# A change to a kernel

A Trainium2 kernel in Tile. Each change is traced through the code before it is run; then its result is given, and at the end why.

## The inputs

From the reference program:

~~~python
D_MODEL = 1024
BATCH = 1
SEQ = 256
DEPTH = 2
HEAD_DIM = 64
A_Q_HEADS = 8
A_KV_HEADS = 2
A_BLOCK = 128
WINDOW = 128
ROPE_THETA = 10000.0
B_HEADS = 8
GRID_W = 64
NA_MAX_KH = 8
NA_KW = 16
NA_QBLOCK_W = 16
NA_SPAN_W = 2 * NA_KW
A_Q_DIM = A_Q_HEADS * HEAD_DIM
A_KV_DIM = A_KV_HEADS * HEAD_DIM
B_DIM = B_HEADS * HEAD_DIM
ATTN_IN = A_Q_DIM + 2 * A_KV_DIM + 3 * B_DIM
ATTN_OUT = A_Q_DIM + B_DIM
SSM_D_INNER = 2 * D_MODEL
SSM_HEAD_DIM = 64
SSM_HEADS = SSM_D_INNER // SSM_HEAD_DIM
SSM_GROUPS = 8
SSM_STATE = 128
SSM_CONV = 5
SSM_CHUNK = 128
SSM_CONV_DIM = SSM_D_INNER + 2 * SSM_GROUPS * SSM_STATE
SSM_IN = SSM_D_INNER + SSM_CONV_DIM + 2 * SSM_HEADS
D_FF = 4 * D_MODEL
DN_ALPHA = (2 * DEPTH) ** 0.25
DN_BETA = (8 * DEPTH) ** -0.25
LN_EPS = 1e-5
RMS_EPS = 1e-5
NEG_INF = -1e30
N_ATTN_LAYERS = (DEPTH + 1) // 2
N_SSM_LAYERS = DEPTH // 2
MIX_WIDTH = D_MODEL
CONV_CH = MIX_WIDTH // 2
CONV_GROUPS = 8
CONV_K = 31
DIFF_WIDTH = MIX_WIDTH - CONV_CH
D_FF_2 = 2816
def setup_inputs(seed=0):
    out = dict(first_inputs(seed))
    for name, value in second_inputs(seed + 1).items():
        if name != "x":
            out[name + "_2"] = value
    return out
def setup_inputs(seed=0):
    import zlib
    import numpy as np
    out = dict(_drawn_inputs(seed))
    spreads = {}
    factors = {'attn_sink': 8.0,
     'attn_rpb': 8.0,
     'ssm_conv_b': 4.026,
     'ssm_D': 4.839,
     'ffn1_norm_2': 4.919,
     'mix_norm_2': 2.914,
     'conv_norm_2': 20.475,
     'q_norm_2': 6.886,
     'k_norm_2': 7.37,
     'lambda_q2_2': 6.746,
     'lambda_k2_2': 3.6,
     'subln_norm_2': 18.095,
     'ffn2_norm_2': 6.152,
     'conv_b_2': 5.845,
     'lambda_q1_2': 5.435}
    for name, (base, spread) in spreads.items():
        noise = np.random.default_rng([zlib.crc32(name.encode()), seed]).standard_normal(out[name].shape)
        drawn = base * np.exp(spread * noise) if base else spread * noise
        out[name] = __import__('jax').numpy.asarray(drawn.astype(out[name].dtype))
    for name, factor in factors.items():
        out[name] = (out[name] * factor).astype(out[name].dtype)
    return out
~~~

## The kernel

This version passes the check below. Parts that the changes do not touch are left out, as marked.

~~~python
import math
from contextlib import ExitStack
import numpy as np
import concourse.bass as bass
import concourse.tile as tile
from concourse import mybir
F32 = mybir.dt.float32
F32R = mybir.dt.float32r
AF = mybir.ActivationFunctionType
ALU = mybir.AluOpType
AX = mybir.AxisListType
PSUM = bass.MemoryType.PSUM
DRAM = bass.MemoryType.DRAM
T = 256
DM = 1024
KM = DM // 128
ALPHA = float(4 ** 0.25)
NEG = -1e30
DFF = 4096
DFF2 = 2816
ATTN_SCALE = 0.125
def dap(ap, offset, dims):
    return bass.AP(tensor=ap.tensor, offset=ap.offset + offset, ap=[list(d) for d in dims])
def row_bcast(ap, offset, n, parts=128):
    return dap(ap, offset, [[0, parts], [1, n]])
class Net:
    def __init__(self, tc, ctx, I, out):
        self.tc, self.nc, self.I, self.out = tc, tc.nc, I, out
        self.ctx = ctx
        pool = lambda **k: ctx.enter_context(tc.tile_pool(**k))
        self.const = pool(name="const", bufs=1)
        self.wst = pool(name="wst", bufs=3)
        self.wring = pool(name="wring", bufs=6)
        self.xp = pool(name="xp", bufs=1)
        self.hid = pool(name="hid", bufs=3)
        self.gv = pool(name="gv", bufs=3)
        self.sm = pool(name="sm", bufs=24)
        self.dram = pool(name="dram", bufs=1, space=DRAM)
        self.ps_acc = pool(name="ps_acc", bufs=4, space=PSUM)
        self.ps_up = pool(name="ps_up", bufs=2, space=PSUM)
        self.ps_tr = pool(name="ps_tr", bufs=2, space=PSUM)
        nc = self.nc
        self.ident = self.const.tile([128, 128], F32, name="ident")
        nc.gpsimd.dma_start(out=self.ident, in_=I["c_ident"])
        self.ones = self.const.tile([128, 128], F32, name="ones")
        nc.gpsimd.memset(self.ones, 1.0)
        self.neghalf = self.const.tile([128, 16], F32, name="neghalf")
        nc.gpsimd.memset(self.neghalf, -0.5)
        self.X = self.xp.tile([128, 2, DM], F32, name="X")
        self.xh = self.xp.tile([128, KM, T], F32R, name="xh")
        self.xl = self.xp.tile([128, KM, T], F32R, name="xl")
    def unit(self, srcs, a):
        nc = self.nc
        st = self.wst.tile([128, 2048], F32, tag="st", name="st")
# ... lines 55 to 61 left out
        half = a // 2
        res = []
        for i in range(2):
            h = self.wring.tile([128, 1024], F32R, tag="wh", name="wh")
            l = self.wring.tile([128, 1024], F32R, tag="wl", name="wl")
            hv = h[:, 0:half * b].rearrange("p (a b) -> p a b", a=half)
            lv = l[:, 0:half * b].rearrange("p (a b) -> p a b", a=half)
            s = v[:, i * half:(i + 1) * half, :]
            nc.scalar.copy(hv, s)
            nc.vector.tensor_tensor(lv, s, hv.bitcast(F32), op=ALU.subtract)
            for k in range(half):
                res.append((hv[:, k, :], lv[:, k, :]))
        return res
    def up_weights(self, segs):
        n = sum(w for _, _, w in segs)
        a = 8 if n <= 256 else 4
        ks = []
        for k0 in range(0, KM, a):
            srcs = [W[k0 * 128:(k0 + a) * 128, c:c + w].rearrange("(k p) c -> p k c", p=128) for W, c, w in segs]
            ks.append((k0, a, srcs))
        return n, ks
    def mm3(self, out, xh, xl, wh, wl, start, stop):
        mm = self.nc.tensor.matmul
        mm(out, xh, wh, start=start, stop=False)
        mm(out, xh, wl, start=False, stop=False)
        mm(out, xl, wh, start=False, stop=stop)
    def up(self, segs, t_outer=False, pool=None, tag="up"):
        n, ks = self.up_weights(segs)
        pool = pool or self.ps_up
        ps = [pool.tile([128, 512], F32, tag=tag, name=f"up{t}") for t in range(2)]
        def do(k, w, t):
            sl = slice(t * 128, (t + 1) * 128)
            self.mm3(ps[t][:, 0:n], self.xh[:, k, sl], self.xl[:, k, sl], w[0], w[1], k == 0, k == KM - 1)
        if t_outer:
            wk = []
            for k0, a, srcs in ks:
                wk += self.unit(srcs, a)
            for t in range(2):
                for k in range(KM):
                    do(k, wk[k], t)
        else:
            for k0, a, srcs in ks:
                for i, w in enumerate(self.unit(srcs, a)):
                    for t in range(2):
                        do(k0 + i, w, t)
        return ps
    def down_weights(self, W, k0):
        return self.unit([W[k0 * 128:(k0 + 2) * 128, :].rearrange("(k p) c -> p k c", p=128)], 2)
    def down_mm(self, acc, h, k, w, t, start, stop):
        sl = slice(t * 128, (t + 1) * 128)
        hh, hl = h[0][:, k, sl], h[1][:, k, sl]
        mm = self.nc.tensor.matmul
        c0, c1 = slice(0, 512), slice(512, 1024)
        mm(acc[t][0], hh, w[0][:, c0], start=start, stop=False)
        mm(acc[t][0], hh, w[1][:, c0], start=False, stop=False)
        mm(acc[t][1], hh, w[0][:, c1], start=start, stop=False)
        mm(acc[t][1], hh, w[1][:, c1], start=False, stop=False)
        mm(acc[t][0], hl, w[0][:, c0], start=False, stop=stop)
        mm(acc[t][1], hl, w[0][:, c1], start=False, stop=stop)
    def new_acc(self):
        return [[self.ps_acc.tile([128, 512], F32, tag="acc", name=f"acc{t}{c}") for c in range(2)] for t in range(2)]
    def down(self, acc, items, W, first, tail=None):
        for i in range(0, len(items), 2):
            ws = self.down_weights(W, items[i][2])
            for (h, k, wk), w in zip(items[i:i + 2], ws):
                for t in range(2):
                    self.down_mm(acc, h, k, w, t, first, False)
                first = False
    def down_tail(self, acc, items, W, first, finish):
        ws = []
        for i in range(0, len(items), 2):
            ws += self.down_weights(W, items[i][2])
        for t in range(2):
            for j, ((h, k, wk), w) in enumerate(zip(items, ws)):
                self.down_mm(acc, h, k, w, t, first and j == 0, j == len(items) - 1)
            finish(t)
    def split_T(self, src, n, dh, dl):
        nc = self.nc
        ps = self.ps_tr.tile([128, 512], F32, tag="tr", name="tr")
        for i in range(n):
            nc.tensor.transpose(ps[:, i * 128:(i + 1) * 128], src[:, i * 128:(i + 1) * 128], self.ident)
        v = ps[:, 0:n * 128].rearrange("p (a b) -> p a b", a=n)
        nc.scalar.copy(dh, v)
        nc.vector.tensor_tensor(dl, v, dh.bitcast(F32), op=ALU.subtract)
    def new_hid(self):
        hh = self.hid.tile([128, 4, T], F32R, tag="hh", name="hh")
        hl = self.hid.tile([128, 4, T], F32R, tag="hl", name="hl")
        return hh, hl
    def split_hid(self, h, src, n, t, k0=0):
        sl = slice(t * 128, (t + 1) * 128)
        self.split_T(src, n, h[0][:, k0:k0 + n, sl], h[1][:, k0:k0 + n, sl])
    def split_x(self, src, t, c):
        sl = slice(t * 128, (t + 1) * 128)
        self.split_T(src, 4, self.xh[:, 4 * c:4 * c + 4, sl], self.xl[:, 4 * c:4 * c + 4, sl])
    def load_row(self, ap, offset, n=DM, tag="g"):
        t = self.gv.tile([128, n], F32, tag=tag, name="gv")
        self.nc.gpsimd.dma_start(out=t, in_=row_bcast(ap, offset, n))
        return t
    def rsqrt(self, dst, src, eps):
        self.nc.vector.tensor_scalar(dst, src, eps, None, op0=ALU.add)
        self.pow_neg_half(dst)
    def pow_neg_half(self, dst):
        n = dst.shape[1]
        self.nc.gpsimd.tensor_tensor(dst, dst, self.neghalf[:, 0:n], op=ALU.pow)
    def post_ln(self, acc, g, b, transpose=True):
        nc = self.nc
        def finish(t):
            X = self.X
            st = self.sm.tile([128, 2, 6], F32, tag="tiny", name="bst")
            mv = self.sm.tile([128, 2], F32, tag="tiny", name="mv")
            rs = self.sm.tile([128, 1], F32, tag="tiny", name="rs")
            hv = [slice(0, 512), slice(512, 1024)]
            for c in range(2):
                nc.vector.scalar_tensor_tensor(X[:, t, hv[c]], X[:, t, hv[c]], ALPHA, acc[t][c], op0=ALU.mult, op1=ALU.add)
                nc.vector.bn_stats(st[:, c, :], X[:, t, hv[c]])
            nc.vector.bn_aggr(mv, st)
            self.rsqrt(rs, mv[:, 1:2], 1e-5)
            for c in range(2):
                x = X[:, t, hv[c]]
                nc.vector.scalar_tensor_tensor(x, x, mv[:, 0:1], g[:, hv[c]], op0=ALU.subtract, op1=ALU.mult)
                nc.vector.scalar_tensor_tensor(x, x, rs, b[:, hv[c]], op0=ALU.mult, op1=ALU.add)
                if transpose:
                    self.split_x(x, t, c)
        return finish
    def rms(self, t, g):
        nc = self.nc
        X = self.X
        ss = self.sm.tile([128, 2], F32, tag="tiny", name="ss")
        rs = self.sm.tile([128, 1], F32, tag="tiny", name="rs")
        for c in range(2):
            jk = self.sm.tile([128, 512], F32, tag="hn", bufs=2, name="jk")
            nc.scalar.activation(jk, X[:, t, c * 512:(c + 1) * 512], AF.Square, scale=1.0 / 32.0, accum_out=ss[:, c:c + 1])
        nc.vector.tensor_scalar(rs, ss[:, 0:1], ss[:, 1:2], 1e-6, op0=ALU.add, op1=ALU.add)
        self.pow_neg_half(rs)
        for c in range(2):
            sl = slice(c * 512, (c + 1) * 512)
            h = self.sm.tile([128, 512], F32, tag="hn", bufs=2, name="hn")
            nc.vector.scalar_tensor_tensor(h, X[:, t, sl], rs, g[:, sl], op0=ALU.mult, op1=ALU.mult)
            self.split_x(h, t, c)
    def residual_rms(self, acc, g, scale):
        nc = self.nc
        def finish(t):
            for c in range(2):
                x = self.X[:, t, c * 512:(c + 1) * 512]
                nc.vector.scalar_tensor_tensor(x, acc[t][c], scale, x, op0=ALU.mult, op1=ALU.add)
                if g is None:
                    self.nc.sync.dma_start(
                        out=self.out[0, t * 128:(t + 1) * 128, c * 512:(c + 1) * 512], in_=x)
            if g is not None:
                self.rms(t, g)
        return finish
    def mlp(self, W1, W2, finish_of):
        nc = self.nc
        NJ = DFF // 512
        acc = None
        hs = []
        with self.tc.tile_pool(name="mlp", bufs=2) as tp:
            for j in range(NJ):
                ps = self.up([(W1, j * 512, 512)], t_outer=(j == 0))
                h = self.new_hid()
                hs.append(h)
                for t in range(2):
                    r = tp.tile([128, 512], F32, tag="r", name="r")
                    s = tp.tile([128, 512], F32, tag="s", name="s")
# ... lines 226 to 228 left out
                if j == 0:
                    acc = self.new_acc()
                else:
                    self.down(acc, [(hs[j - 1], k, 4 * (j - 1) + k) for k in range(4)], W2, j == 1)
            self.down_tail(acc, [(hs[-1], k, 4 * (NJ - 1) + k) for k in range(4)], W2, False, finish_of(acc))
    def swiglu(self, Wg, Wu, Wd, finish_of):
        nc = self.nc
        chunks = [(c, min(512, DFF2 - c)) for c in range(0, DFF2, 512)]
        pend = []
        acc = None
        first = True
        with self.tc.tile_pool(name="ffn", bufs=2) as tp:
            for j, (c0, n) in enumerate(chunks):
                m = n // 128
                pg = self.up([(Wg, c0, n)], t_outer=(j == 0))
                sg = []
                for t in range(2):
                    s = tp.tile([128, 512], F32, tag=f"sg{t}", name="sg")
                    nc.scalar.activation(s[:, 0:n], pg[t][:, 0:n], AF.Silu)
                    sg.append(s)
                if pend:
                    self.down(acc, pend[:2], Wd, first)
                    first = False
                    pend = pend[2:]
                pu = self.up([(Wu, c0, n)])
                h = self.new_hid()
                for t in range(2):
                    s = sg[t][:, 0:n]
                    nc.vector.tensor_tensor(s, s, pu[t][:, 0:n], op=ALU.mult)
                    self.split_hid(h, s, m, t)
                if acc is None:
                    acc = self.new_acc()
                items = [(h, k, c0 // 128 + k) for k in range(m)]
# ... lines 262 to 268 left out
    def attn_prep(self, ap):
        nc, I = self.nc, self.I
        c = {}
        c["cos"] = ap.tile([128, 2, 32], F32, name="cos")
        c["sin"] = ap.tile([128, 2, 32], F32, name="sin")
        nc.gpsimd.dma_start(out=c["cos"], in_=I["c_cos"].rearrange("(t p) d -> p t d", p=128))
        nc.gpsimd.dma_start(out=c["sin"], in_=I["c_sin"].rearrange("(t p) d -> p t d", p=128))
        c["band"] = ap.tile([128, 2, T], F32, name="band")
        nc.gpsimd.dma_start(out=c["band"], in_=I["c_band"].rearrange("(t p) d -> p t d", p=128))
        c["sink"] = ap.tile([128, 8], F32, name="sink")
        nc.gpsimd.dma_start(out=c["sink"], in_=row_bcast(I["attn_sink"], 0, 8))
        c["nsink"] = ap.tile([128, 8], F32, name="nsink")
        nc.vector.tensor_scalar(c["nsink"], c["sink"], -1.0, None, op0=ALU.mult)
        n = 8 * 15 * 31
        sk = self.dram.tile([64, n], F32, name="rpb_skew")
        nc.gpsimd.dma_start(out=sk, in_=row_bcast(I["attn_rpb"], 0, n, 64))
        bt = ap.tile([128, 8, 6, 64], F32, name="rpb_bt")
# ... lines 286 to 291 left out
        nm = ap.tile([128, 64], F32, name="na_mask")
# ... lines 293 to 297 left out
    def transposes(self, dst, src, n, eng):
        nc = self.nc
        ps = self.ps_tr.tile([128, 512], F32, tag="tr", name="tr")
        for i in range(n):
            nc.tensor.transpose(ps[:, i * 128:(i + 1) * 128], src[:, i * 128:(i + 1) * 128], self.ident)
        eng(dst, ps[:, 0:n * 128].rearrange("p (a b) -> p a b", a=n))
    def rope(self, ap, c, ps, nh, t, outs):
# ... lines 305 to 308 left out
        m1 = ap.tile([128, nh, 2, 32], F32, tag="m1", bufs=1, name="m1")
        m2 = ap.tile([128, nh, 2, 32], F32, tag="m2", bufs=1, name="m2")
# ... lines 311 to 317 left out
    def softmax_pair(self, ap, t, a, j, q, k, bias, nmx, sums, nsink):
        nc = self.nc
        ps = self.ps_acc.tile([128, 2, T], F32, tag="acc", name="sc")
# ... lines 321 to 323 left out
        s = ap.tile([128, 2, T], F32, tag="s", bufs=3, name="s")
        nc.vector.scalar_tensor_tensor(s, ps, ATTN_SCALE, bias, op0=ALU.mult, op1=ALU.add)
        h2 = slice(4 * a + j, 4 * a + j + 3, 2)
        mx = self.sm.tile([128, 2], F32, tag="tiny", name="mx")
# ... lines 328 to 335 left out
        pt = ap.tile([128, 2, 2, 128], F32, tag="pt", bufs=8, name="pt")
# ... lines 337 to 339 left out
    def attn(self, finish_of):
        nc, I = self.nc, self.I
        W, Wo = I["attn_w_in"][0], I["attn_w_out"][0]
        with self.tc.tile_pool(name="attn", bufs=1) as ap:
            c = self.attn_prep(ap)
            qT = [ap.tile([128, 4, T], F32, name=f"qT{i}") for i in range(2)]
            kA = ap.tile([128, 2, T], F32, name="kA")
            kB = ap.tile([128, 4, T], F32, name="kB")
            vA = ap.tile([128, 2, 128], F32, name="vA")
            vB = ap.tile([128, 2, 512], F32, name="vB")
            def nat(name="nat"):
                return ap.tile([128, 512], F32, tag="nat", bufs=2, name=name)
# ... lines 352 to 363 left out
            def heads(t, part):
                nmx = self.sm.tile([128, 8], F32, tag="tiny", name="nmx")
                sums = self.sm.tile([128, 8], F32, tag="tiny", name="sums")
# ... lines 367 to 379 left out
                if part == 0:
                    es = self.sm.tile([128, 8], F32, tag="tiny", name="es")
# ... lines 382 to 384 left out
                rd = self.sm.tile([128, 8], F32, tag="tiny", name="rd")
                nc.vector.reciprocal(rd, sums)
                return pts, rd
            def pv(t, part, pts, rd, h, pool, tag):
                po = pool.tile([128, 8, 64], F32, tag=tag, name="po")
                for hd in range(8):
                    for kt in range(2):
                        v = vA[:, kt, (hd // 4) * 64:(hd // 4) * 64 + 64] if part == 0 else vB[:, kt, hd * 64:hd * 64 + 64]
                        nc.tensor.matmul(po[:, hd], pts[hd][:, kt], v, start=kt == 0, stop=kt == 1)
                on = nat("on")
                nc.vector.tensor_tensor(on.rearrange("p (h d) -> p h d", h=8), po,
                                        rd.unsqueeze(2).to_broadcast([128, 8, 64]), op=ALU.mult)
                self.split_hid(h, on, 4, t)
# ... lines 398 to 416 left out
    def ssm_prep(self, sp):
        nc, I = self.nc, self.I
        c = {}
        tri = sp.tile([128, 2, 128], F32, name="tri")
        nc.gpsimd.dma_start(out=tri, in_=I["c_tri"].rearrange("d p l -> p d l"))
        c["tri"] = tri
        for nm, src in (("dtb", "ssm_dt_bias"), ("an", "ssm_A_log")):
            c[nm] = sp.tile([128, 64], F32, name=nm)
            nc.gpsimd.dma_start(out=c[nm], in_=row_bcast(I[src], 0, 64))
        nc.scalar.activation(c["an"], c["an"], AF.Exp)
        c["D"] = sp.tile([128, 32], F32, name="Dsk")
        nc.gpsimd.dma_start(out=c["D"], in_=row_bcast(I["ssm_D"], 0, 32))
        cw = sp.tile([128, 32, 6], F32, name="scw")
        for q in range(4):
            n = sp.tile([6, 1024], F32, tag="ar", bufs=3, name="scwn")
# ... lines 432 to 434 left out
            ps = self.ps_tr.tile([128, 512], F32, tag="tr", name="scps")
# ... lines 436 to 440 left out
    def ssm_dt(self, sp, c, ps, off):
        nc = self.nc
        dt = sp.tile([128, 2, 64], F32, name="dt")
        c["dt"] = dt
        tmp = lambda nm: sp.tile([128, 128], F32, tag="E", bufs=5, name=nm)
# ... lines 446 to 460 left out
        a = sp.tile([128, 2, 64], F32, name="adt")
        nc.vector.scalar_tensor_tensor(a, dt, -1.0, c["an"].unsqueeze(1).to_broadcast([128, 2, 64]),
                                       op0=ALU.mult, op1=ALU.mult)
        aT = self.ps_tr.tile([64, 2, 2, 128], F32, tag="tr", name="aT")
# ... lines 465 to 467 left out
        ar = sp.tile([64, 2, 128], F32, name="arow64")
        nc.vector.tensor_copy(ar[0:32], aT[0:32, 0])
        nc.vector.tensor_copy(ar[32:64], aT[32:64, 1])
        c["adram"] = self.dram.tile([64, T], F32, name="a_rows")
        nc.gpsimd.dma_start(out=c["adram"], in_=ar.rearrange("h t l -> h (t l)"))
        ac = self.ps_tr.tile([128, 4, 64], F32, tag="tr", name="acps")
# ... lines 474 to 476 left out
        acol = sp.tile([128, 4, 64], F32, name="acol")
        nc.scalar.copy(acol, ac)
        xc = sp.tile([128, 64], F32, name="xcol")
# ... lines 480 to 483 left out
    def ssm_conv(self, sp, c, nats, col, ct, out):
        nc = self.nc
        ps = self.ps_tr.tile([128, 2, T], F32, tag="tr", name="cvps")
# ... lines 487 to 489 left out
        x = sp.tile([128, 2, T], F32, tag="cin", bufs=2, name="cin")
# ... lines 491 to 500 left out
    def ssm(self, finish_of):
        nc, I = self.nc, self.I
        W, Wo = I["ssm_w_in"][0], I["ssm_w_out"][0]
        with self.tc.tile_pool(name="ssm", bufs=1) as sp:
# ... lines 505 to 507 left out
            def nats_of(ps, n):
                r = []
                for t in range(2):
                    x = sp.tile([128, 512], F32, tag=f"nat{t}", bufs=1, name="nat")
                    nc.scalar.copy(x[:, 0:n], ps[t][:, 0:n])
                    r.append(x)
                return r
            def cb(g0, B, C):
                for i in range(2):
                    ps = self.ps_tr.tile([128, 4, 128], F32, tag="tr", name="cbps")
                    for s in range(2):
                        nc.tensor.matmul(ps[:, 2 * s:2 * s + 2], B[:, i, s * 128:(s + 1) * 128], C[:, i], start=True, stop=True)
                    m = sp.tile([128, 2, 3, 128], F32, tag="cbm", bufs=2, name="cbm")
                    for d in range(2):
                        nc.vector.tensor_tensor(m[:, d, 0:2], ps[:, 0:4:3], c["tri"][:, d:d + 1].to_broadcast([128, 2, 128]),
                                                op=ALU.mult)
                        nc.scalar.copy(m[:, d, 2], ps[:, 1 + d])
                    cbm[g0 + i] = m
            def bc(g0):
                B = sp.tile([128, 2, T], F32, tag="Bt", name="Bt")
                C = sp.tile([128, 2, T], F32, tag="Ct", name="Ct")
# ... lines 529 to 540 left out
            def decay(g):
                Ms = {}
                for d in range(2):
                    ar = sp.tile([128, 4, T], F32, tag="ar", bufs=3, name="ar")
                    h0 = 32 * d + 4 * g
                    nc.gpsimd.dma_start(out=ar, in_=row_bcast(c["adram"][:, :], h0 * T, 4 * T).rearrange("p (h l) -> p h l", h=4))
                    for u in range(2):
                        E = sp.tile([128, 2, 3, 128], F32, tag="E", bufs=5, name="E")
                        for i in range(2):
                            h = 2 * u + i
                            for b, (lt, sc) in enumerate(((0, c["acol"][:, 0]), (1, c["acol"][:, 1]), (1 - d, c["xcol"]))):
                                nc.vector.tensor_scalar(E[:, i, b], ar[:, h, lt * 128:(lt + 1) * 128],
                                                        sc[:, h0 + h:h0 + h + 1], 0.0, op0=ALU.subtract, op1=ALU.min)
                        nc.scalar.activation(E, E, AF.Exp)
                        Ms[d, u] = E
                return Ms
            def group(g, hid, k0):
                ps = self.up([(W, 2048 + 256 * g, 256), (W, 256 * g, 256)])
                nat = nats_of(ps, 256)
                sz = sp.tile([128, 2, 256], F32, tag="sz", bufs=2, name="sz")
                for t in range(2):
                    nc.scalar.activation(sz[:, t], ps[t][:, 256:512], AF.Silu)
                xc = sp.tile([128, 2, T], F32, tag="xc", bufs=2, name="xc")
                self.ssm_conv(sp, c, nat, 0, 2 * g, xc)
                Ms = decay(g)
                for d in range(2):
                    for u in range(2):
                        E = Ms[d, u].rearrange("p h b l -> p h (b l)")
                        nc.vector.tensor_tensor(E, E, cbm[g][:, d].rearrange("p b l -> p (b l)").unsqueeze(1).to_broadcast([128, 2, 384]),
                                                op=ALU.mult)
                px = self.ps_tr.tile([128, 2, 256], F32, tag="tr", name="xnps")
                for t in range(2):
                    for i in range(2):
                        nc.tensor.transpose(px[:, t, i * 128:(i + 1) * 128], xc[:, i, t * 128:(t + 1) * 128], self.ident)
                xd = []
                pxv = px.rearrange("p t (h d) -> p t h d", h=4)
                for d in range(2):
                    x = sp.tile([128, 2, 4, 64], F32, tag=f"xd{d}", bufs=1, name="xd")
# ... lines 579 to 581 left out
                xD = sp.tile([128, 2, 4, 64], F32, tag="xD", bufs=1, name="xD")
                nc.vector.tensor_tensor(xD, pxv, c["D"][:, 4 * g:4 * g + 4].unsqueeze(1).unsqueeze(3).to_broadcast([128, 2, 4, 64]), op=ALU.mult)
                py = self.ps_tr.tile([128, 2, 4, 64], F32, tag="tr", name="yps")
                for h in range(4):
                    for l in range(2):
                        todo = [(0, l, l), (1, l, l), (1 - l, 2, 1 - l)]
                        for j, (d, b, s) in enumerate(todo):
                            nc.tensor.matmul(py[:, l, h], Ms[d, h // 2][:, h % 2, b], xd[d][:, s, h], start=j == 0, stop=j == 2)
                y = sp.tile([128, 2, 256], F32, tag="y", bufs=1, name="y")
                nc.vector.tensor_tensor(y, py.rearrange("p t h d -> p t (h d)"), xD.rearrange("p t h d -> p t (h d)"), op=ALU.add)
                nc.vector.tensor_tensor(y, y, sz, op=ALU.mult)
                ss = self.sm.tile([128, 2], F32, tag="tiny", name="yss")
                for t in range(2):
                    nc.scalar.activation(sz[:, t], y[:, t], AF.Square, scale=1.0 / 16.0, accum_out=ss[:, t:t + 1])
                nc.vector.tensor_scalar(ss, ss, 1e-5, None, op0=ALU.add)
                self.pow_neg_half(ss)
                nw = sp.tile([128, 256], F32, tag="nw", bufs=2, name="nw")
# ... lines 599 to 601 left out
                pt = self.ps_tr.tile([128, 2, T], F32, tag="tr", name="ytps")
                for i in range(2):
                    for t in range(2):
                        nc.tensor.transpose(pt[:, i, t * 128:(t + 1) * 128], y[:, t, i * 128:(i + 1) * 128], self.ident)
                dh, dl = hid[0][:, k0:k0 + 2], hid[1][:, k0:k0 + 2]
                nc.scalar.copy(dh, pt)
                nc.vector.tensor_tensor(dl, pt, dh.bitcast(F32), op=ALU.subtract)
            pend = None
            acc = None
            for p in range(4):
                g0 = order[2 * p]
                bc(g0)
                if pend is not None:
                    if acc is None:
                        acc = self.new_acc()
                    self.down(acc, pend, Wo, p == 1)
                h = self.new_hid()
                group(g0, h, 0)
                group(g0 + 1, h, 2)
                pend = [(h, k, 2 * g0 + k) for k in range(4)]
            self.down_tail(acc, pend, Wo, False, finish_of(acc))
    def diff_prep(self):
        nc, I = self.nc, self.I
        pool = self.ctx.enter_context(self.tc.tile_pool(name="diffc", bufs=1))
        bt = pool.tile([128, 4, T], F32, name="t5_bt")
        self.t5 = bt
        with self.tc.tile_pool(name="t5", bufs=1) as p:
            rb = p.tile([33, 4], F32, name="rb")
            nc.gpsimd.memset(rb[32:33], NEG)
            nc.gpsimd.dma_start(out=rb[0:32], in_=I["rel_bias_2"])
            rbb = p.tile([33, 4, 128], F32, name="rbb")
            nc.gpsimd.tensor_copy(rbb, rb.unsqueeze(2).to_broadcast([33, 4, 128]))
            oh = p.tile([33, 384], F32, name="oh")
            nc.gpsimd.dma_start(out=oh, in_=I["c_t5"])
            tab = p.tile([128, 4, 384], F32, name="tab")
            for h in range(4):
                ps = self.ps_tr.tile([128, 512], F32, tag="tr", name="t5ps")
                nc.tensor.matmul(ps[:, 0:384], rbb[:, h], oh, start=True, stop=True)
                nc.scalar.copy(tab[:, h], ps[:, 0:384])
            sk = self.dram.tile([128, 1536], F32, name="t5_skew")
            nc.gpsimd.dma_start(out=sk, in_=tab.rearrange("p h j -> p (h j)"))
            nc.gpsimd.dma_start(out=bt, in_=dap(sk[:, :], 128, [[1535, 128], [384, 4], [1, T]]))
        self.lam = []
        for l in range(2):
            lv = pool.tile([128, 4, 64], F32, name=f"lv{l}")
            for i, nm in enumerate(("q1", "k1", "q2", "k2")):
                nc.gpsimd.dma_start(out=lv[:, i], in_=row_bcast(I[f"lambda_{nm}_2"], l * 64, 64))
            pr = pool.tile([128, 2, 64], F32, name=f"lp{l}")
            nc.vector.tensor_tensor(pr, lv[:, 0:4:2], lv[:, 1:4:2], op=ALU.mult)
            e = pool.tile([128, 2], F32, name=f"le{l}")
            nc.vector.tensor_reduce(e, pr, axis=AX.X, op=ALU.add)
            nc.scalar.activation(e, e, AF.Exp)
            nl = pool.tile([128, 1], F32, name=f"nl{l}")
            li = 0.8 - 0.6 * math.exp(-0.3 * l)
            nc.vector.tensor_scalar(nl, e[:, 1:2], e[:, 0:1], -li, op0=ALU.subtract, op1=ALU.add)
            sub = pool.tile([128, 128], F32, name=f"sub{l}")
            nc.gpsimd.dma_start(out=sub, in_=row_bcast(I["subln_norm_2"], l * 128, 128))
            nc.vector.tensor_scalar(sub, sub, 1.0 - li, None, op0=ALU.mult)
            cw = pool.tile([33, 512], F32, name=f"cwn{l}")
# ... lines 661 to 663 left out
            ps = self.ps_tr.tile([128, 512], F32, tag="tr", name="cps")
            for i in range(4):
                nc.tensor.transpose(ps[:, 33 * i:33 * i + 33], cw[:, i * 128:(i + 1) * 128], self.ident[0:33, 0:33])
            cT = pool.tile([128, 4, 33], F32, name=f"cT{l}")
            nc.scalar.copy(cT.rearrange("p a b -> p (a b)"), ps[:, 0:132])
            qkT = pool.tile([128, 2], F32, name=f"qkT{l}")
            for i, nm in enumerate(("q_norm_2", "k_norm_2")):
                for r in range(2):
                    nc.gpsimd.dma_start(out=qkT[64 * r:64 * r + 64, i:i + 1],
                                        in_=I[nm][l:l + 1].rearrange("a b -> b a"))
            self.lam.append((nl, sub, qkT, cT))
    def diff(self, l, finish_of):
        nc, I = self.nc, self.I
        W, Wo = I["w_in_2"][l], I["w_out_2"][l]
        nl, sub, qkT, cT = self.lam[l]
        with self.tc.tile_pool(name="diff", bufs=1) as dp:
            ut = dp.tile([128, 4, 30 + T], F32, name="ut")
            nc.gpsimd.memset(ut[:, :, 0:30], 0.0)
            y = dp.tile([128, 4, T], F32, name="y")
            qT = dp.tile([128, 4, T], F32, name="qTd")
            kT = dp.tile([128, 4, T], F32, name="kTd")
            v = dp.tile([128, 2, 512], F32, name="vd")
            def nat(name="nat"):
                return dp.tile([128, 512], F32, tag="nat", bufs=3, name=name)
            ps = self.up([(W, 512, 512)], t_outer=True)
            sg = []
            for t in range(2):
                s = nat("sg")
                nc.scalar.activation(s, ps[t], AF.Sigmoid)
                sg.append(s)
            ps = self.up([(W, 0, 512)])
            for t in range(2):
                nc.vector.tensor_tensor(sg[t], sg[t], ps[t], op=ALU.mult)
                self.transposes(ut[:, :, 30 + t * 128:30 + (t + 1) * 128], sg[t], 4, nc.scalar.copy)
            for d, col, i in ((qT, 1024, 0), (kT, 1536, 1)):
                ps = self.up([(W, col, 512)])
                for t in range(2):
                    n = nat()
                    r = self.sm.tile([128, 8], F32, tag="tiny", name="qr")
                    nc.scalar.activation(n, ps[t], AF.Square)
                    nc.vector.tensor_reduce(r, n.rearrange("p (h d) -> p h d", h=8), axis=AX.X, op=ALU.add)
                    nc.vector.tensor_scalar(r, r, 1.0 / 64.0, 1e-6, op0=ALU.mult, op1=ALU.add)
                    self.pow_neg_half(r)
                    nc.vector.tensor_tensor(n.rearrange("p (h d) -> p h d", h=8), ps[t].rearrange("p (h d) -> p h d", h=8),
# ... lines 708 to 710 left out
            def heads(t):
                kn = 128 * (t + 1)
                nmx = self.sm.tile([128, 2, 4], F32, tag="tiny", name="dnmx")
                sums = self.sm.tile([128, 2, 4], F32, tag="tiny", name="dsums")
                es = {}
                for a in range(2):
                    for m in range(2):
                        sc = self.ps_acc.tile([128, 2, T], F32, tag="acc", name="sc")
                        pr = slice(64 * m, 64 * m + 64)
                        for u in range(2):
                            nc.tensor.matmul(sc[:, u, 0:kn], qT[pr, 2 * a + u, t * 128:(t + 1) * 128],
                                             kT[pr, 2 * a + u, 0:kn], start=True, stop=True)
                        s = dp.tile([128, 2, T], F32, tag="s", bufs=5, name="s")
                        sv = s[:, :, 0:kn]
                        nc.vector.scalar_tensor_tensor(sv, sc[:, :, 0:kn], ATTN_SCALE, self.t5[:, 2 * a:2 * a + 2, T - kn:T],
                                                       op0=ALU.mult, op1=ALU.add)
                        mx = nmx[:, m, 2 * a:2 * a + 2]
                        nc.vector.tensor_reduce(mx, sv, axis=AX.X, op=ALU.max)
# ... lines 729 to 734 left out
                rd = self.sm.tile([128, 2, 4], F32, tag="tiny", name="drd")
                nc.vector.reciprocal(rd, sums)
                cc = self.sm.tile([128, 4], F32, tag="tiny", name="dcc")
                nc.vector.scalar_tensor_tensor(cc, sums[:, 0], nl, rd[:, 1], op0=ALU.mult, op1=ALU.mult)
                pts = []
                for a in range(2):
                    e0, e1 = es[a, 0], es[a, 1]
                    for u in range(2):
                        h = 2 * a + u
                        nc.vector.scalar_tensor_tensor(e0[:, u, 0:kn], e1[:, u, 0:kn], cc[:, h:h + 1], e0[:, u, 0:kn],
                                                       op0=ALU.mult, op1=ALU.add)
                    pt = dp.tile([128, 2, t + 1, 128], F32, tag=f"pt{t}", bufs=2, name="pt")
                    pst = self.ps_tr.tile([128, 2, t + 1, 128], F32, tag="tr", name="ptps")
                    for u in range(2):
                        for kt in range(t + 1):
                            nc.tensor.transpose(pst[:, u, kt], e0[:, u, kt * 128:(kt + 1) * 128], self.ident)
                    (nc.scalar.copy if a else nc.vector.tensor_copy)(pt, pst)
                    pts.append(pt)
                return pts, rd
            hc, hd = self.new_hid(), self.new_hid()
            hs = [heads(t) for t in range(2)]
            ps = self.up([(W, 2048, 512)])
            for t in range(2):
                nc.scalar.copy(v[:, t], ps[t])
            for t in range(2):
                pts, rd = hs[t]
                po = self.ps_up.tile([128, 4, 128], F32, tag="up", name="po")
                for h in range(4):
                    for kt in range(t + 1):
                        nc.tensor.matmul(po[:, h], pts[h // 2][:, h % 2, kt], v[:, kt, h * 128:(h + 1) * 128],
                                         start=kt == 0, stop=kt == t)
                n = nat("on")
                ss = self.sm.tile([128, 4], F32, tag="tiny", name="dss")
                for h in range(4):
                    hs_ = slice(h * 128, (h + 1) * 128)
                    nc.scalar.activation(n[:, hs_], po[:, h], AF.Square, scale=rd[:, 0, h:h + 1], accum_out=ss[:, h:h + 1])
                nc.vector.tensor_scalar(ss, ss, 1.0 / 128.0, 1e-6, op0=ALU.mult, op1=ALU.add)
                self.pow_neg_half(ss)
                nc.vector.tensor_tensor(ss, ss, rd[:, 0], op=ALU.mult)
                for h in range(4):
                    hs_ = slice(h * 128, (h + 1) * 128)
                    nc.vector.scalar_tensor_tensor(n[:, hs_], po[:, h], ss[:, h:h + 1], sub, op0=ALU.mult, op1=ALU.mult)
                self.split_hid(hd, n, 4, t)
            acc = self.new_acc()
            self.down(acc, [(hd, k, 4 + k) for k in range(4)], Wo, True)
            sq = dp.tile([128, 4, T], F32, name="sq")
            for i in range(4):
                nc.vector.tensor_scalar(y[:, i], ut[:, i, 0:T], cT[:, i, 0:1], cT[:, i, 31:32], op0=ALU.mult, op1=ALU.add)
            for k in range(1, 31):
                for i in range(4):
                    nc.vector.scalar_tensor_tensor(y[:, i], ut[:, i, k:k + T], cT[:, i, k:k + 1], y[:, i],
                                                   op0=ALU.mult, op1=ALU.add)
            for i in range(4):
                nc.scalar.activation(sq[:, i], y[:, i], AF.Square)
            ms = self.ps_up.tile([128, 2], F32, tag="up", name="ms")
            rs = self.ps_up.tile([128, T], F32, tag="up", name="crs")
            for t in range(2):
                sl = slice(t * 128, (t + 1) * 128)
                for i in range(4):
                    nc.tensor.matmul(ms[:, t:t + 1], sq[:, i, sl], self.ones[:, 0:1], start=i == 0, stop=i == 3)
            r = self.sm.tile([128, 2], F32, tag="tiny", name="cr")
            nc.vector.tensor_scalar(r, ms, 1.0 / 512.0, 1e-6, op0=ALU.mult, op1=ALU.add)
            self.pow_neg_half(r)
            for t in range(2):
                sl = slice(t * 128, (t + 1) * 128)
                dg = dp.tile([128, 128], F32, tag="dg", bufs=2, name="dg")
                nc.vector.tensor_scalar(dg, self.ident, r[:, t:t + 1], None, op0=ALU.mult)
                nc.tensor.matmul(rs[:, sl], self.ones, dg, start=True, stop=True)
            for i in range(4):
                nc.vector.scalar_tensor_tensor(y[:, i], y[:, i], cT[:, i, 32:33], rs, op0=ALU.mult, op1=ALU.mult)
                nc.scalar.activation(y[:, i], y[:, i], AF.Silu)
                nc.scalar.copy(hc[0][:, i], y[:, i])
                nc.vector.tensor_tensor(hc[1][:, i], y[:, i], hc[0][:, i].bitcast(F32), op=ALU.subtract)
            self.down_tail(acc, [(hc, k, k) for k in range(4)], Wo, False, finish_of(acc))
    def load_x(self):
        nc = self.nc
        for t in range(2):
            for c in range(2):
                nc.sync.dma_start(out=self.X[:, t, c * 512:(c + 1) * 512],
                                  in_=self.I["x"][0, t * 128:(t + 1) * 128, c * 512:(c + 1) * 512])
    def first_T(self):
        for t in range(2):
            for c in range(2):
                self.split_x(self.X[:, t, c * 512:(c + 1) * 512], t, c)
    def run(self, stages):
        I = self.I
        self.load_x()
        for si, s in enumerate(stages):
            kind, l = s
            if kind in ("ffn1", "diff") and not hasattr(self, "t5"):
                self.diff_prep()
            nxt = stages[si + 1] if si + 1 < len(stages) else None
            def gamma(s):
                if s is None:
                    return None
                name = {"ffn1": "ffn1_norm_2", "ffn2": "ffn2_norm_2", "diff": "mix_norm_2"}.get(s[0])
                return self.load_row(I[name], s[1] * DM) if name else None
            if si == 0:
                if kind in ("ffn1", "ffn2", "diff"):
                    g = gamma(s)
                    for t in range(2):
                        self.rms(t, g)
                else:
                    self.first_T()
            g_next = gamma(nxt)
            if kind in ("attn", "ssm"):
                g, b = self.load_row(I["ln1_g"], l * DM), self.load_row(I["ln1_b"], l * DM)
                f = self.attn if kind == "attn" else self.ssm
                base = lambda acc: self.post_ln(acc, g, b, transpose=nxt is not None)
                def fin(acc):
                    p = base(acc)
                    def both(t):
                        p(t)
                        if nxt is None:
                            self.nc.sync.dma_start(out=self.out[0, t * 128:(t + 1) * 128, :], in_=self.X[:, t, :])
                    return both
                f(fin)
            elif kind == "mlp":
                g, b = self.load_row(I["ln2_g"], l * DM), self.load_row(I["ln2_b"], l * DM)
                def fin(acc):
                    f = self.post_ln(acc, g, b, transpose=nxt is not None and g_next is None)
                    def both(t):
                        f(t)
                        if g_next is not None:
                            self.rms(t, g_next)
                        if nxt is None:
                            self.nc.sync.dma_start(out=self.out[0, t * 128:(t + 1) * 128, :], in_=self.X[:, t, :])
                    return both
                self.mlp(I["mlp_w1"][l], I["mlp_w2"][l], fin)
            elif kind == "diff":
# ... lines 865 to 868 left out
def consts():
# ... lines 870 to 881 left out
    bucket = np.where(np.arange(384) > 256, 32, bucket)
    return {
        "c_tri": np.stack([np.triu(np.ones((128, 128), np.float32)), np.tril(np.ones((128, 128), np.float32))]),
        "c_t5": (np.arange(33)[:, None] == bucket[None, :]).astype(np.float32),
# ... lines 886 to 891 left out
STAGES = [("attn", 0), ("mlp", 0), ("ssm", 1), ("mlp", 1),
          ("ffn1", 0), ("diff", 0), ("ffn2", 0), ("ffn1", 1), ("diff", 1), ("ffn2", 1)]
_INS = [
# ... lines 895 to 901 left out
def build(tc, I, out, stages=STAGES):
    with ExitStack() as ctx:
        net = Net(tc, ctx, I, out)
        net.run(stages)
def kernel(**inputs):
    import concourse.bacc as bacc
    from concourse.bass_utils import run_bass_kernel_spmd
    nc = bacc.Bacc("TRN2", target_bir_lowering=False, num_devices=1)
    arrays = {f"in_{n}": np.ascontiguousarray(inputs[n]) for n in _INS}
    arrays.update({f"in_{n}": a for n, a in consts().items()})
    I = {k[3:]: nc.dram_tensor(k, a.shape, mybir.dt.from_np(a.dtype), kind="ExternalInput").ap() for k, a in arrays.items()}
    out = nc.dram_tensor("out", (1, T, DM), F32, kind="ExternalOutput").ap()
    with tile.TileContext(nc) as tc:
        build(tc, I, out)
    r = run_bass_kernel_spmd(nc, [arrays], core_ids=[0])
    return r.results[0]["out"]
~~~

## The check

Each version is built for the chip and then run in the instruction-level simulator with its race detector on. The run must end, and the outputs must be finite and agree with the reference within bounds. A version can fail by a data race, a semaphore race, a deadlock, NaN or inf, wrong values, a read of memory that it has not written, or a refusal by the build. The simulator fills memory that was never written with NaN and refuses most reads of bytes that still belong to an earlier tile. Tile gives a tile its slot at its first write; tiles of one tag take their slots in the order in which the code first writes them, while other ready work may be reordered; a deadlock over slots is found when the kernel is built. The race detector takes semaphore waits and drains, with what follows from them, as order. Queue order serves between TensorE's matmuls and transposes, except in the row-tile case below; on another engine it does not order a compute instruction's write after an earlier compute instruction's read, whatever the distance. It also counts as data races, when nothing orders them, two engines on one PSUM bank and 32-partition quadrant, reads included; two matmuls from different row tiles of one tiling mode into one bank and quadrant; and two Pool instructions in which different Q7 cores both read or both write the same 16 partitions, the cores being counted from each operand's start partition. A wait on an engine's compute instruction covers its earlier compute instructions. Most reads of SBUF or PSUM bytes last written under another tensor's name are refused, padding included.

## Change 1, to the kernel above

~~~diff
--- before.py
+++ after.py
@@ -27,6 +27,8 @@
     def __init__(self, tc, ctx, I, out):
         self.tc, self.nc, self.I, self.out = tc, tc.nc, I, out
         self.ctx = ctx
+        self.pool_lo, self.npiece = 0, 0
+        self.first_pool = None
         pool = lambda **k: ctx.enter_context(tc.tile_pool(**k))
         self.const = pool(name="const", bufs=1)
         self.wst = pool(name="wst", bufs=3)
@@ -68,7 +70,9 @@
             lv = l[:, 0:half * b].rearrange("p (a b) -> p a b", a=half)
             s = v[:, i * half:(i + 1) * half, :]
             nc.scalar.copy(hv, s)
-            nc.vector.tensor_tensor(lv, s, hv.bitcast(F32), op=ALU.subtract)
+            self.npiece += 1
+            eng = nc.gpsimd if self.pool_lo and self.npiece % self.pool_lo == 0 else nc.vector
+            eng.tensor_tensor(lv, s, hv.bitcast(F32), op=ALU.subtract)
             for k in range(half):
                 res.append((hv[:, k, :], lv[:, k, :]))
         return res
@@ -88,6 +92,9 @@
     def up(self, segs, t_outer=False, pool=None, tag="up"):
         n, ks = self.up_weights(segs)
         pool = pool or self.ps_up
+        if self.first_pool is not None:
+            pool, tag = self.first_pool
+            self.first_pool = None
         ps = [pool.tile([128, 512], F32, tag=tag, name=f"up{t}") for t in range(2)]
         def do(k, w, t):
             sl = slice(t * 128, (t + 1) * 128)
@@ -118,7 +125,10 @@
         mm(acc[t][1], hh, w[1][:, c1], start=False, stop=False)
         mm(acc[t][0], hl, w[0][:, c0], start=False, stop=stop)
         mm(acc[t][1], hl, w[0][:, c1], start=False, stop=stop)
-    def new_acc(self):
+    def new_acc(self, mixed=False):
+        if mixed:
+            return [[self.ps_acc.tile([128, 512], F32, tag="acc", name=f"acc0{c}") for c in range(2)],
+                    [self.ps_up.tile([128, 512], F32, tag="up", name=f"acc1{c}") for c in range(2)]]
         return [[self.ps_acc.tile([128, 512], F32, tag="acc", name=f"acc{t}{c}") for c in range(2)] for t in range(2)]
     def down(self, acc, items, W, first, tail=None):
         for i in range(0, len(items), 2):
@@ -677,8 +687,7 @@
         W, Wo = I["w_in_2"][l], I["w_out_2"][l]
         nl, sub, qkT, cT = self.lam[l]
         with self.tc.tile_pool(name="diff", bufs=1) as dp:
-            ut = dp.tile([128, 4, 30 + T], F32, name="ut")
-            nc.gpsimd.memset(ut[:, :, 0:30], 0.0)
+            ut = [self.ps_acc.tile([128, 2, T], F32, tag="acc", name="ut") for _ in range(2)]
             y = dp.tile([128, 4, T], F32, name="y")
             qT = dp.tile([128, 4, T], F32, name="qTd")
             kT = dp.tile([128, 4, T], F32, name="kTd")
@@ -694,7 +703,9 @@
             ps = self.up([(W, 0, 512)])
             for t in range(2):
                 nc.vector.tensor_tensor(sg[t], sg[t], ps[t], op=ALU.mult)
-                self.transposes(ut[:, :, 30 + t * 128:30 + (t + 1) * 128], sg[t], 4, nc.scalar.copy)
+                for i in range(4):
+                    nc.tensor.transpose(ut[i // 2][:, i % 2, t * 128:(t + 1) * 128], sg[t][:, i * 128:(i + 1) * 128], self.ident)
+            self.pool_lo = 3
             for d, col, i in ((qT, 1024, 0), (kT, 1536, 1)):
                 ps = self.up([(W, col, 512)])
                 for t in range(2):
@@ -775,19 +786,22 @@
                     hs_ = slice(h * 128, (h + 1) * 128)
                     nc.vector.scalar_tensor_tensor(n[:, hs_], po[:, h], ss[:, h:h + 1], sub, op0=ALU.mult, op1=ALU.mult)
                 self.split_hid(hd, n, 4, t)
-            acc = self.new_acc()
+            acc = self.new_acc(True)
             self.down(acc, [(hd, k, 4 + k) for k in range(4)], Wo, True)
             sq = dp.tile([128, 4, T], F32, name="sq")
-            for i in range(4):
-                nc.vector.tensor_scalar(y[:, i], ut[:, i, 0:T], cT[:, i, 0:1], cT[:, i, 31:32], op0=ALU.mult, op1=ALU.add)
-            for k in range(1, 31):
+            for k in range(30, -1, -1):
+                o = 30 - k
                 for i in range(4):
-                    nc.vector.scalar_tensor_tensor(y[:, i], ut[:, i, k:k + T], cT[:, i, k:k + 1], y[:, i],
-                                                   op0=ALU.mult, op1=ALU.add)
+                    u = ut[i // 2][:, i % 2]
+                    if o == 0:
+                        nc.vector.tensor_scalar(y[:, i], u, cT[:, i, k:k + 1], cT[:, i, 31:32], op0=ALU.mult, op1=ALU.add)
+                    else:
+                        nc.vector.scalar_tensor_tensor(y[:, i, o:], u[:, 0:T - o], cT[:, i, k:k + 1], y[:, i, o:],
+                                                       op0=ALU.mult, op1=ALU.add)
             for i in range(4):
                 nc.scalar.activation(sq[:, i], y[:, i], AF.Square)
-            ms = self.ps_up.tile([128, 2], F32, tag="up", name="ms")
-            rs = self.ps_up.tile([128, T], F32, tag="up", name="crs")
+            ms = self.ps_tr.tile([128, 2], F32, tag="tr", name="ms")
+            rs = self.ps_tr.tile([128, T], F32, tag="tr", name="crs")
             for t in range(2):
                 sl = slice(t * 128, (t + 1) * 128)
                 for i in range(4):
@@ -805,7 +819,9 @@
                 nc.scalar.activation(y[:, i], y[:, i], AF.Silu)
                 nc.scalar.copy(hc[0][:, i], y[:, i])
                 nc.vector.tensor_tensor(hc[1][:, i], y[:, i], hc[0][:, i].bitcast(F32), op=ALU.subtract)
+            self.first_pool = (self.ps_acc, "acc")
             self.down_tail(acc, [(hc, k, k) for k in range(4)], Wo, False, finish_of(acc))
+            self.pool_lo = 0
     def load_x(self):
         nc = self.nc
         for t in range(2):
~~~

### Trace

1. The hunks in order.
 - `__init__`: Python fields `pool_lo`, `npiece`, `first_pool`.
 - `unit`: with `pool_lo` set, each third low-part subtraction moves from Vector to GpSimd (tags `wl`, `wh`, `st`, all SBUF).
 - `up`: a one-shot redirect of its two PSUM tiles to `first_pool`.
 - `new_acc(mixed)`: row half 0 in `ps_acc`, half 1 in `ps_up`.
 - `diff`: `ut` becomes two PSUM tiles `[128, 2, T]` of tag `acc`; the SBUF tile and its memset go.
 - `diff`: eight direct transposes into `ut` replace the `tr` tile and ScalarE copy; `pool_lo = 3` follows.
 - `diff`: `new_acc(True)`, the conv loop with k running down, `ms` and `rs` in `ps_tr`.
 - End of `diff`: `first_pool` set before `down_tail`, `pool_lo = 0` after.

2. The low part on GpSimd. Operands are `lv` (F32R, `wring`), `s` (F32, from `st`) and `hv.bitcast(F32)`. The lines that define `v` and `b` are left out; the printed `st` comes from `wst`, which is SBUF, so no PSUM operand is printed. Subtraction on GpSimd is an ordinary elementwise op. All three operands span 128 partitions from 0, so core k serves partitions 16k to 16k+15 of each. The neighbouring Pool compute instructions in this phase are `pow_neg_half` calls, on tiles starting at partition 0, so no two cores meet on one group of 16. Each piece reads a whole `hv` after ScalarE wrote it, an edge Tile draws. Does the output dtype matter? It is the same F32R tile with the same shape; the result is a written conversion as on Vector. No printed line has Pool write F32R, so this leaves a small uncertainty about the builder.

3. `npiece` counts 1, 2, 3, and so on across calls; which piece lands on Pool depends on the count, but each `lv` still has exactly one writer before its matmuls. `pool_lo` returns to 0 after each `diff`.

4. The `acc` slots, four banks. On entry to `diff` the earlier `acc` tiles have been read by the preceding finish. First writes of the tag in code order: `ut[0]` (t=0, i=0), `ut[1]` (t=0, i=2), then the `sc` tiles of `heads`, eight over both t, then `acc00`, `acc01`. Slots 0 and 1 are held by `ut` until the last conv read. Each `sc` is read only by the `scalar_tensor_tensor` into `s`, so slots 2 and 3 rotate: sc1 to 2, sc2 to 3, sc3 to 2 after its reader. After sc8, `acc00` and `acc01` take 2 and 3. Total 2+2 = 4. Would the old `new_acc()` have needed four? Yes, and `mixed` is what avoids that.

5. Could fewer `sc` banks bring two row tiles together? `pr` is 0:64 for m=0 and 64:128 for m=1, so row tiles differ. If one bank serves m=0 then m=1, the second matmul waits for the Vector read of the first tile, which itself waited for the first matmuls. Any slot choice is therefore ordered.

6. The `up` slots, two banks. `po` for t=0 and t=1 is read by ScalarE and Vector into `n`. Then `acc10` and `acc11` take both after those reads. The former users of `up` here, `ms` and `rs`, would never get a slot, but they are moved. No `self.up` call stands between `new_acc(True)` and the end of `down_tail`. They are released by `finish(1)`.

7. The `tr` slots, two banks. `ms` is first written after the squares; its reader is the `tensor_scalar` into `r`. `rs` is first written after `r` and read by the four normalising ops. The preceding `tr` tiles, from `split_hid(hd, ...)`, do not depend on them. At `finish(0)`, `split_x` takes `tr` again once they are read; `down_tail` needs `hc`, which already follows the `rs` reads. No cycle appears.

8. Writes to `ut`. `ut[i // 2][:, i % 2, t*128:(t+1)*128]`: t=0, i=0 writes `ut[0]` columns 0 to 127; i=1 writes 256 to 383; t=1, i=3 writes `ut[1]` 384 to 511. All 512 columns of both banks are covered. Each tile is 2 × 256 × 4 = 2048 bytes, one bank. The transposes are fp32 and nothing accumulates here, so clearing of `has_written` over the bank does no harm. Readers are Vector only, after all writes; the Trainium skill's PSUM page makes two engines on one bank and quadrant the hazard, and Tile serialises same-bank pairs within a tensor.

9. The conv indices. The old form: y[x] = b + Σ w[k]·P[x+k] with P[j] = u[j−30], zero for j<30. New: y[x] gets w[k]·u[x−o], o = 30−k, for x ≥ o. Trip one: k=30, o=0, all 256 columns written as u·w[30]+b. Middle: k=15, o=15, `y[15:256]` from `u[0:241]`, 241 each. Last: k=0, o=30, `y[30:256]` from `u[0:226]`. The skipped terms are the zero pad. The removed memset had no other printed reader. Weight index `k` goes with shift 30−k, matching. Only the summation order changes.

10. Operand legality of the conv. `u` is the one PSUM tensor input, `y` is SBUF, `cT` a pointer scalar in SBUF. The PSUM page allows at most one tensor input from PSUM; the final `y * cT * rs` op likewise has one. In-place `y` has identical input and output ranges, and successive trips on one i are a dependency Tile tracks. At o=0 the `tensor_scalar` writes `y` fully before any read.

11. Mixed accumulators in `down_mm`: four separate banks, each started at the first trip for its t (`first` is cleared after both t) and closed by `down_tail` with `stop` at j=3. `acc[t][c]` indexing is kept; names `acc10`, `acc11` carry `up` slots, same `[128, 512]` shape.

12. `first_pool`. After `diff` the next stage is `ffn2` in both layers, so swiglu's first `up` takes two `acc` tiles. `finish` makes no `up` call. `ut` is read before `hc`, so its two banks are free; `pg` for t=0 can start once X columns exist. Then `pu` takes `up` after `finish(1)`. Next `new_acc()` needs four `acc` slots: `pg` is freed by its Silu reads, and the diff accumulators by finish. No later instruction holds `pg`. The middle of `heads`, the q/k scaling lines and swiglu's end are left out; the printed lines decide the slots.

13. Weighing. No data race, unwritten read or slot cycle follows. The riskiest access is `ut` held in two `acc` banks across `heads` and `down`; `acc = self.new_acc(True)` closes it with exactly four banks in use. The remaining doubt is the F32R output on Pool. The forecast is a pass.

Verdict before the run: it passes the check (chance of passing: 88 in 100).

### Result

The version passed the check.

## Why change 1 passed

A near version deadlocked:

~~~text
DeadlockException: Deadlock detected!
Tile gv_11778 (needed by I-11779, InstDMACopy from kernel.py::168) is waiting for a slot of tag 'g' of pool 'gv' (bufs=3); all of that tag's slots are held by gv_10390, gv_8038, gv_9002.
Tile ms_8842 (needed by I-8844, InstMatmult from kernel.py::808) is waiting for a slot of tag 'up' of pool 'ps_up' (bufs=2); all of that tag's slots are held by acc10_8643, acc11_8644.
Tile wh_9021 (needed by I-9023, InstTensorCopy from kernel.py::72) is waiting for a slot of tag 'wh' (without tag= or offset=, a tile's tag is its name) of pool 'wring' (bufs=6); all of that tag's slots are held by wh_8879, wh_8883, wh_8889, wh_8893, wh_9011, wh_9015.
[cut]
~~~

From that version to this one:

~~~diff
--- before.py
+++ after.py
@@ -801,6 +801,6 @@
             for i in range(4):
                 nc.scalar.activation(sq[:, i], y[:, i], AF.Square)
-            ms = self.ps_up.tile([128, 2], F32, tag="up", name="ms")
-            rs = self.ps_up.tile([128, T], F32, tag="up", name="crs")
+            ms = self.ps_tr.tile([128, 2], F32, tag="tr", name="ms")
+            rs = self.ps_tr.tile([128, T], F32, tag="tr", name="crs")
             for t in range(2):
                 sl = slice(t * 128, (t + 1) * 128)
~~~

The tightest place is the `up` tag, where `ps_up` has `bufs=2`. `new_acc(True)` puts `acc10` and `acc11` there. The printed `down_mm` calls of `self.down` write them, and they stay held until `down_tail` ends and `finish(1)` reads them. `down_tail` needs `hc`, which needs the normalising ops that read `rs`. `rs` needs `dg`, which needs `r`, and `r` needs `ms`. A request for `ms` on tag `up` would therefore wait on itself.

The near version shows this: `ms_8842` waits for tag `up`, "held by acc10_8643, acc11_8644". The only lines that differ move `ms` and `rs` to `ps_tr`. Its two `tr` slots were last used by `self.split_hid(hd, n, 4, t)`, whose reads do not depend on the convolution, and the next `tr` users are in `finish`, after `rs` is read. The waits of `wh_9021` and `gv_11778` are likely later work stuck behind the same cycle.

The rule comes from the code and the message: a tile needs a free slot of its tag, freed only after the holder's last use. The other four banks also balance: two `ut` tiles plus `acc00` and `acc01` fill `ps_acc`. The shifted convolution stays in range, from 256 columns at `o = 0` to 226 at `o = 30`.

The trace in hindsight. The forecast was right. Step 6 decided the case: it says `ms` and `rs` on tag `up` "would never get a slot", which is the near version's deadlock, and step 7 shows that the two `tr` slots are free. Step 13 names `ut` in two `acc` banks as the riskiest access, while the run shows the `up` slots to be at least as tight; step 6 had closed them. The pass settles for the builder the doubt in steps 2 and 13 about GpSimd writing the F32R `lv`; on the chip that is not run. Step 2 rested on the unprinted definition of `v`, and step 12 on a swiglu end that is left out.

To carry over. When accumulators move into another PSUM pool, list every tile of that tag first written while they are held, and check whether their release depends on any of those tiles; such a tile needs a slot that they do not hold, here, with both `up` slots held, one of another tag.
